# Block with two half-step feed-forwards around HGRN and gated delta-rule branches

A Trainium2 kernel in Tile, and a series of changes to it. Each change is traced through the code, then its result is given.

The kernel keeps 512 tokens of a 1024-wide residual `h` in SBUF, transposed, and runs a half-step gated feed-forward, a mixer, a second half-step feed-forward and a final RMS norm. Dense products split each operand into a high and a low part and sum three TensorE products in PSUM, with weights streamed by DMA into `raw` slots and split into `whi` and `wlo` slots. The mixer runs eight HGRN heads through `h_scores` and `h_out`, then eight pairs of delta-rule heads through `g_qk`, `g_inv` and `g_rec`, and `g_qk` runs up to two pairs ahead. The pool `mp` holds the mixer's tiles in tags with fixed slot counts, and parts of `h` serve as scratch after the residual has been spilled to `hd`. Recorded tile dependencies order the engines, and a slot passes on only after every access to its earlier tile.

## The inputs

The reference program's inputs, by name, type and shape:

~~~text
x: float32 [1, 512, 1024]
ffn1_norm: float32 [1, 1024]
ffn1_w_in: float32 [1, 1024, 5632]
ffn1_w_out: float32 [1, 2816, 1024]
mix_norm: float32 [1, 1024]
w_in: float32 [1, 1024, 12320]
hgrn_lb_logits: float32 [2, 1024]
hgrn_out_norm: float32 [1, 128]
gdn_conv_w: float32 [1, 4, 4096]
gdn_a_log: float32 [1, 16]
gdn_dt_bias: float32 [1, 16]
gdn_out_norm: float32 [1, 128]
w_branch_hgrn: float32 [1, 1024, 1024]
w_branch_gdn: float32 [1, 2048, 1024]
w_out: float32 [1, 1024, 1024]
ffn2_norm: float32 [1, 1024]
ffn2_w_in: float32 [1, 1024, 5632]
ffn2_w_out: float32 [1, 2816, 1024]
final_norm: float32 [1024]
~~~

## The kernel

This version passes the check below.

~~~python
from contextlib import ExitStack
import numpy as np
import concourse.bass as bass
import concourse.tile as tile
from concourse import mybir
F32 = mybir.dt.float32
F32R = mybir.dt.float32r
I32 = mybir.dt.int32
AF = mybir.ActivationFunctionType
ALU = mybir.AluOpType
PSUM = bass.MemoryType.PSUM
DRAM = bass.MemoryType.DRAM
P = 128
T = 512
NT = T // P
D = 1024
KD = D // P
FF = 2816
KF = FF // P
EPS = 1e-6
HH = 8
QH = 8
VH = 16
C_F1, C_MX, C_F2, C_FN, C_HN, C_GN, C_LB, C_CV = 0, 8, 16, 24, 32, 33, 34, 50
C_N = C_CV + 32 * 4
LEVELS = (1, 2, 4, 8, 16)
def body(tc, xT, cst, sqc, hmask, dta, w1a, w2a, wt, wn, wab, wbh, wbg, wo, w1b, w2b, yT, dbg=None):
    nc = tc.nc
    pe, act, dve, pool, sp = nc.tensor, nc.scalar, nc.vector, nc.gpsimd, nc.sync
    ctx = ExitStack()
    cp = ctx.enter_context(tc.tile_pool(name="cp", bufs=1))
    wp = ctx.enter_context(tc.tile_pool(name="wp", bufs=1))
    psd = ctx.enter_context(tc.tile_pool(name="psd", bufs=3, space=PSUM))
    psc = ctx.enter_context(tc.tile_pool(name="psc", bufs=5, space=PSUM))
    dr = ctx.enter_context(tc.tile_pool(name="dr", bufs=1, space=DRAM))
    h = cp.tile([P, KD, T], F32, name="h")
    cs = cp.tile([P, C_N], F32, name="cs")
    act.dma_start(cs, cst)
    for kt in range(KD):
        sp.dma_start(h[:, kt], xT[:, kt])
    sq = cp.tile([P, 3, P], F32, name="sq")
    act.dma_start(sq, sqc)
    ident, tri, strict = sq[:, 0], sq[:, 1], sq[:, 2]
    hm = cp.tile([P, 5, 64], F32, name="hm")
    act.dma_start(hm, hmask[:, 0:5])
    dtab = cp.tile([16, 2], F32, name="dtab")
    act.dma_start(dtab, dta)
    ones = cp.tile([P, P], F32, name="ones")
    dve.memset(ones, 1.0)
    mhalf = cp.tile([P, 16], F32, name="mhalf")
    dve.memset(mhalf, -0.5)
    uh = cp.tile([P, KD, T], F32R, name="uh")
    ul = cp.tile([P, KD, T], F32R, name="ul")
    acc = cp.tile([P, T], F32, name="acc")
    rbc = cp.tile([P, T], F32, name="rbc")
    rcol = cp.tile([P, 4], F32, name="rcol")
    rhalf = cp.tile([P, 4], F32, name="rhalf")
    def slab(src):
        f = src.shape[-1]
        raw = wp.tile([P, 512], F32, tag="raw", name="raw", bufs=3)
        hi = wp.tile([P, 512], F32R, tag="whi", name="whi", bufs=5)
        lo = wp.tile([P, 512], F32R, tag="wlo", name="wlo", bufs=5)
        sp.dma_start(raw[:, :f], src)
        with tc.high_priority():
            act.copy(hi[:, :f], raw[:, :f])
            dve.tensor_tensor(lo[:, :f], raw[:, :f], hi[:, :f].bitcast(F32), op=ALU.subtract)
        return hi, lo
    def mm3(pt, ah, al, bh, bl, first, last):
        pe.matmul(pt, ah, bh, start=first, stop=False)
        pe.matmul(pt, ah, bl, start=False, stop=False)
        pe.matmul(pt, al, bh, start=False, stop=last)
    def dense(src, nk, xs, m=P, pool_=None):
        pt = psd.tile([P, T], F32, tag="mm", name="pmm")
        k = 0
        while k < nk:
            n = min(512 // m, nk - k)
            hi, lo = slab(src[:, k * m:(k + n) * m])
            for i in range(n):
                a, b = xs(k + i)
                mm3(pt[:m], hi[:, i * m:(i + 1) * m], lo[:, i * m:(i + 1) * m], a, b,
                    k + i == 0, k + i == nk - 1)
            k += n
        return pt
    def ux(k):
        return uh[:, k], ul[:, k]
    def prep(kt, c0):
        g = cs[:, c0 + kt:c0 + kt + 1]
        act.activation(uh[:, kt], h[:, kt], AF.Copy, scale=g)
        dve.scalar_tensor_tensor(ul[:, kt], h[:, kt], g, uh[:, kt].bitcast(F32),
                                 op0=ALU.mult, op1=ALU.subtract)
    def sqacc(kt, pl, sq_ta=False):
        if kt == 0:
            act.activation(acc, h[:, kt], AF.Square)
        else:
            s = pl.tile([P, T], F32, tag="ta" if sq_ta else "sqt", name="sqt", bufs=6 if sq_ta else 1)
            act.activation(s, h[:, kt], AF.Square)
            pool.tensor_tensor(acc, acc, s, op=ALU.add)
    def stats(pl):
        pt = psc.tile([P, T], F32, tag="c", name="pst")
        for i in range(NT):
            pe.matmul(pt[:, i:i + 1], acc[:, i * P:(i + 1) * P], ones[:, :1], start=True, stop=True)
        v = pl.tile([P, 4], F32, name="msq", bufs=1)
        dve.tensor_scalar(v, pt[:, :4], 1.0 / D, EPS, op0=ALU.mult, op1=ALU.add)
        pool.tensor_tensor(rcol, v, mhalf[:, :4], op=ALU.pow)
        pb = psc.tile([P, T], F32, tag="c", name="pbc")
        for i in range(NT):
            pe.matmul(pb[:, i * P:(i + 1) * P], rcol[:, i:i + 1].to_broadcast([P, P]), ident,
                      start=True, stop=True)
        act.copy(rbc, pb)
    def ffn(w1, w2, c0, after):
        with tc.tile_pool(name="ff", bufs=1) as fp:
            gh = fp.tile([P, KF, T], F32R, name="gh")
            gl = fp.tile([P, KF, T], F32R, name="gl")
            for j in range(KF):
                pa = dense(w1[j, 0], KD, ux)
                a = fp.tile([P, T], F32, name="fa", bufs=2)
                dve.tensor_tensor(a, pa, rbc, op=ALU.mult)
                pb = dense(w1[j, 1], KD, ux)
                b = fp.tile([P, T], F32, name="fb", bufs=2)
                dve.tensor_tensor(b, pb, rbc, op=ALU.mult)
                act.activation(a, a, AF.Silu)
                dve.tensor_tensor(a, a, b, op=ALU.mult)
                act.copy(gh[:, j], a)
                dve.tensor_tensor(gl[:, j], a, gh[:, j].bitcast(F32), op=ALU.subtract)
            for d in range(KD):
                pt = dense(w2[d], KF, lambda k: (gh[:, k], gl[:, k]))
                dve.scalar_tensor_tensor(h[:, d], pt, 0.5, h[:, d], op0=ALU.mult, op1=ALU.add)
                after(d, fp)
    def nextnorm(c0, spill=None, sq_ta=False):
        def after(d, pl):
            if spill is not None:
                sp.dma_start(spill[d], h[:, d])
            if c0 is not None:
                prep(d, c0)
            sqacc(d, pl, sq_ta)
            if d == KD - 1:
                stats(pl)
        return after
    with tc.tile_pool(name="p0", bufs=1) as p0:
        for kt in range(KD):
            prep(kt, C_F1)
        for kt in range(KD):
            sqacc(kt, p0)
        stats(p0)
    hd = dr.tile([KD, P, T], F32, name="hd")
    ffn(w1a, w2a, C_F1, nextnorm(C_MX, hd))
    if dbg is not None and "h1" in dbg:
        sp.dma_start(dbg["h1"], h)
    with tc.tile_pool(name="mp", bufs=1) as mp:
        mixer(tc, mp, locals())
    if dbg is not None and "h2" in dbg:
        sp.dma_start(dbg["h2"], h)
    ffn(w1b, w2b, C_F2, nextnorm(None))
    with tc.tile_pool(name="fo", bufs=3) as fo:
        for kt in range(KD):
            o = fo.tile([P, T], F32, name="yo")
            dve.scalar_tensor_tensor(o, h[:, kt], cs[:, C_FN + kt:C_FN + kt + 1], rbc,
                                     op0=ALU.mult, op1=ALU.mult)
            sp.dma_start(yT[:, kt], o)
    ctx.close()
def mixer(tc, mp, e):
    nc = tc.nc
    pe, act, dve, pool, sp = nc.tensor, nc.scalar, nc.vector, nc.gpsimd, nc.sync
    cs, ident, tri, strict, hm, ones, mhalf = (e[k] for k in ("cs", "ident", "tri", "strict", "hm", "ones", "mhalf"))
    uh, ul, rbc, rcol, rhalf, h = (e[k] for k in ("uh", "ul", "rbc", "rcol", "rhalf", "h"))
    psc, dr, dense, slab, mm3, ux, hd, dbg = (
        e[k] for k in ("psc", "dr", "dense", "slab", "mm3", "ux", "hd", "dbg"))
    wt, wn, wab, wbh, wbg, wo, dta, psd = (e[k] for k in ("wt", "wn", "wab", "wbh", "wbg", "wo", "dtab", "psd"))
    def ps(name):
        return psc.tile([P, T], F32, tag="c", name=name)
    def v3(ap, a):
        return ap.rearrange("p (a b) -> p a b", a=a)
    def bc(ap, n):
        return ap.unsqueeze(2).to_broadcast([ap.shape[0], ap.shape[1], n])
    def mid(ap, n):
        return ap.unsqueeze(1).to_broadcast([ap.shape[0], n, ap.shape[1]])
    def alloc(tag, bufs):
        def f(name, shape=(P, T), dt=F32):
            return mp.tile(list(shape), dt, tag=tag, name=name, bufs=bufs)
        return f
    ot = alloc("ot", 16)
    ta = alloc("ta", 6)
    tm = alloc("tm", 7)
    places = {}
    for size, names in ((1024, "n2:2 gz:2 fs:1 ut:1"), (512, "kn:3 gm:1 qm:3 gb:2 ln:1 at:4 vb:4 t64:1 on:2"),
                        (256, "ft:1 tp:1 thg:2 x:1 we:1 s:2 w:1"), (128, "jk:1 fm:1"), (64, "sm:3")):
        for it in names.split():
            n, b = it.split(":")
            places[n] = alloc(n, int(b))
    hv = h.rearrange("p (a b) t -> p a (b t)", a=4)
    eye4 = e["hmask"][:, 5:9].rearrange("p a (i c) -> p (a i) c", c=8)
    def natural(i, use):
        sl = [slab(wn[i][:, q * 512:(q + 1) * 512]) for q in range(4)]
        for half in range(2):
            pt = psd.tile([P, T], F32, tag="mm", name="pnat")
            for s in range(2):
                t = 2 * half + s
                o = pt[:, s * 256:(s + 1) * 256]
                for k in range(KD):
                    hi, lo = sl[k // 2]
                    c = slice((k % 2) * 256, (k % 2) * 256 + 256)
                    mm3(o, uh[:, k, t * P:(t + 1) * P], ul[:, k, t * P:(t + 1) * P], hi[:, c], lo[:, c],
                        k == 0, k == KD - 1)
                with tc.high_priority():
                    use(t, o)
    def gate_nat(i, g):
        def use(t, o):
            th = places["thg"]("thg", (P, 256))
            act.activation(th, o, AF.Tanh, scale=rhalf[:, t:t + 1])
            dve.scalar_tensor_tensor(g[:, t], th, 1.0, o, op0=ALU.add, op1=ALU.mult)
        natural(i, use)
        return g
    def normed(src, out):
        pt = dense(src, KD, ux)
        with tc.high_priority():
            dve.tensor_tensor(out, pt, rbc, op=ALU.mult)
    dve.tensor_scalar(rhalf, rcol, 0.5, None, op0=ALU.mult)
    lb0, lb1 = cs[:, C_LB:C_LB + 8], cs[:, C_LB + 8:C_LB + 16]
    lm = mp.tile([P, 6, 8], F32, name="lm")
    dve.tensor_tensor(lm[:, 0], lb0, lb1, op=ALU.max)
    dve.tensor_tensor(lm[:, 1], lb0, lm[:, 0], op=ALU.subtract)
    dve.tensor_tensor(lm[:, 2], lb1, lm[:, 0], op=ALU.subtract)
    act.activation(lm[:, 1:3], lm[:, 1:3], AF.Exp)
    dve.tensor_tensor(lm[:, 3], lm[:, 1], lm[:, 2], op=ALU.add)
    dve.reciprocal(lm[:, 3], lm[:, 3])
    cf = mp.tile([P, 3, 8], F32, name="cf")
    dve.tensor_tensor(lm[:, 4], lm[:, 1], lm[:, 3], op=ALU.mult)
    dve.tensor_tensor(lm[:, 5], lm[:, 2], lm[:, 3], op=ALU.mult)
    dve.tensor_scalar(cf[:, 1], lm[:, 5], 0.5, None, op0=ALU.mult)
    dve.tensor_tensor(cf[:, 0], lm[:, 4], cf[:, 1], op=ALU.add)
    dve.tensor_scalar(cf[:, 2], cf[:, 1], -1.0, None, op0=ALU.mult)
    nat = mp.tile([P, NT, 64], F32, name="nat")
    g_nat = nat[:, :, 0:16]
    beta = nat[:, :, 32:48]
    gx = mp.tile([P, 5, NT, 16], F32, name="gx")
    gam, gend, eg, eend, ek = (gx[:, i] for i in range(5))
    gtd = dr.tile([16, T], F32, name="gtd")
    def decays():
        pab = dense(wab, KD, ux, m=64)
        dt_b, a_log = dta[:, 0:1], dta[:, 1:2]
        ab = h[:64, 0]
        pool.memset(ab, 0.0)
        z = h[:64, 1]
        dve.tensor_tensor(z, pab[:64], rbc[:64], op=ALU.mult)
        z2 = h[:16, 2]
        dve.tensor_scalar(z2, z[:16], dt_b, None, op0=ALU.add)
        w = [h[:16, 3 + i] for i in range(4)]
        dve.scalar_tensor_tensor(w[0], z2, -1.0, z2, op0=ALU.mult, op1=ALU.min)
        act.activation(w[0], w[0], AF.Exp)
        dve.tensor_scalar(w[1], w[0], 1.0, None, op0=ALU.add)
        act.activation(w[2], w[1], AF.Ln)
        dve.scalar_tensor_tensor(w[3], w[1], 1.0, w[0], op0=ALU.subtract, op1=ALU.subtract)
        dve.tensor_tensor(w[2], w[2], w[3], op=ALU.subtract)
        dve.scalar_tensor_tensor(w[2], z2, 0.0, w[2], op0=ALU.max, op1=ALU.add)
        ea = tm("ea", (16, 1))
        act.activation(ea, a_log, AF.Exp)
        dve.tensor_scalar(ab[:16], w[2], ea, -1.0, op0=ALU.mult, op1=ALU.mult)
        act.activation(ab[32:48], z[32:48], AF.Tanh, scale=0.5)
        dve.tensor_scalar(ab[32:48], ab[32:48], 1.0, 0.5, op0=ALU.add, op1=ALU.mult)
        pn = ps("pn")
        for c in range(NT):
            pe.transpose(pn[:, c * 64:(c + 1) * 64], ab[:, c * P:(c + 1) * P], ident[:64, :64])
        act.copy(nat, v3(pn[:, :256], NT))
        pg = ps("pg")
        pe.matmul(pg[:, 0:64], tri, g_nat, start=True, stop=True)
        pe.matmul(pg[:, 64:128], ones, g_nat, start=True, stop=True)
        dve.tensor_copy(gx[:, 0:2], pg[:, :128].rearrange("p (a b c) -> p a b c", a=2, b=NT))
        dve.tensor_tensor(ek, gend, gam, op=ALU.subtract)
        act.activation(eg, gam, AF.Exp)
        act.activation(eend, gend, AF.Exp)
        act.activation(ek, ek, AF.Exp)
        pgt = ps("pgt")
        for c in range(NT):
            pe.matmul(pgt[:16, c * P:(c + 1) * P], g_nat[:, c], tri, start=True, stop=True)
        gt = h[:16, 7]
        dve.tensor_copy(gt, pgt[:16])
        sp.dma_start(gtd, gt)
    def together(*gens):
        gens = list(gens)
        while gens:
            gens = [g for g in gens if next(g, gens) is not gens]
    def h_qf(hd_):
        qs = ta("qs")
        normed(wt[hd_], qs)
        th = ta("th")
        act.activation(th, qs, AF.Tanh, scale=0.5)
        qq = places[("fs", "ut")[hd_ % 2]]("qq", (P, NT, 192))
        dve.scalar_tensor_tensor(qq[:, :, :P], v3(th, NT), 1.0, v3(qs, NT), op0=ALU.add, op1=ALU.mult)
        fs = ta("fs")
        normed(wt[8 + hd_], fs)
        act.activation(fs, fs, AF.Tanh, scale=0.5)
        f = places["at"]("f")
        dve.tensor_scalar(f, fs, cf[:, 1, hd_:hd_ + 1], cf[:, 0, hd_:hd_ + 1], op0=ALU.mult, op1=ALU.add)
        ke = places[("kn", "vb")[hd_ % 2]]("ke")
        dve.tensor_scalar(ke, fs, cf[:, 2, hd_:hd_ + 1], cf[:, 1, hd_:hd_ + 1], op0=ALU.mult, op1=ALU.add)
        return qq, f, ke
    def h_vg(p_):
        v = places["n2"]("v", (P, NT, 256))
        natural(p_, lambda t, o: act.activation(v[:, t], o, AF.Copy, scale=rcol[:, t:t + 1]))
        return v, gate_nat(4 + p_, places["gz"]("hg", (P, NT, 256)))
    def h_scores(hd_, qq, f, ke, res):
        qp = places["gb"]("qp")
        dve.tensor_tensor(v3(qp, NT), qq[:, :, :P], v3(f, NT), op=ALU.mult)
        q4 = qp.rearrange("p (c g b) -> p c g b", c=NT, b=2)
        dve.tensor_copy(qq[:, :, P:192], q4[:, :, :, 1])
        at = places["on"]("ah", (P, NT, P))
        fl = f
        pd = [ps("pd"), ps("pd2")]
        for c in range(NT):
            pe.matmul(pd[c // 2][:, (c % 2) * 192:(c % 2) * 192 + 192], ke[:, c * P:(c + 1) * P], qq[:, c],
                      start=True, stop=True)
        for i in range(2):
            dve.tensor_tensor(at[:, 2 * i:2 * i + 2], v3(pd[i][:, :384], 2)[:, :, :P], mid(ident, 2), op=ALU.mult)
        for li, hh in enumerate((1, 2, 4, 8, 16, 32, 64)):
            n2 = T // (2 * hh)
            av = at.rearrange("p c (g two b) -> p c g two b", two=2, b=hh)
            if hh == 1:
                for i in range(2):
                    dve.copy_predicated(av[:, 2 * i:2 * i + 2, :, 1, 0], mid(hm[:, li].bitcast(I32), 2),
                                        v3(pd[i][:, :384], 2)[:, :, P:192])
            elif hh <= 16:
                pl = ps("pl")
                qv = qp.rearrange("p (c g two b) -> p c g two b", c=NT, two=2, b=hh)
                for c in range(NT):
                    pe.matmul(pl[:, c * 64:(c + 1) * 64], ke[:, c * P:(c + 1) * P], qv[:, c, :, 1],
                              start=True, stop=True)
                for c in range(NT):
                    dve.copy_predicated(av[:, c, :, 1], v3(hm[:, li].bitcast(I32), 64 // hh),
                                        v3(pl[:, c * 64:(c + 1) * 64], 64 // hh))
            else:
                pl = ps("pl")
                for c in range(NT):
                    for b in range(64 // hh):
                        s0 = 2 * b * hh
                        pe.matmul(pl[s0:s0 + hh, c * hh:(c + 1) * hh], ke[:, c * P + s0:c * P + s0 + hh],
                                  qp[:, c * P + s0 + hh:c * P + s0 + 2 * hh], start=True, stop=True)
                for b in range(64 // hh):
                    s0 = 2 * b * hh
                    act.copy(at[s0:s0 + hh, :, s0 + hh:s0 + 2 * hh], v3(pl[s0:s0 + hh, :NT * hh], NT))
            fv = fl.rearrange("p (g two) -> p g two", two=2)
            qv = qp.rearrange("p (g two b) -> p g two b", two=2, b=hh)
            kv = ke.rearrange("p (g two b) -> p g two b", two=2, b=hh)
            dve.tensor_tensor(qv[:, :, 1], qv[:, :, 1], bc(fv[:, :, 0], hh), op=ALU.mult)
            pool.tensor_tensor(kv[:, :, 0], kv[:, :, 0], bc(fv[:, :, 1], hh), op=ALU.mult)
            fn = (places[("x", "we")[hd_ % 2]] if hh == 1 else places[("w", "ft")[hd_ % 2]] if hh == 2 else tm)(f"fl{hh}", (P, n2))
            dve.tensor_tensor(fn, fv[:, :, 0], fv[:, :, 1], op=ALU.mult)
            fl = fn
            yield
        res += [qp, ke, at, fl]
    def h_out(hd_, qp, ke, at, fe, v, g):
        hs = slice((hd_ % 2) * P, (hd_ % 2) * P + P)
        pk = ps("pk")
        for c in range(NT - 1):
            pe.transpose(pk[:, c * P:(c + 1) * P], ke[:, c * P:(c + 1) * P], ident)
        kn = places[("gm", "qm")[hd_ % 2]]("hkn", (P, NT - 1, P))
        act.copy(kn, v3(pk[:, :(NT - 1) * P], NT - 1))
        po = ps("po")
        s = None
        for c in range(NT):
            o = po[:, c * P:(c + 1) * P]
            pe.matmul(o, at[:, c], v[:, c, hs], start=True, stop=c == 0)
            if c > 0:
                pe.matmul(o, qp[:, c * P:(c + 1) * P], s, start=False, stop=True)
            if c < NT - 1:
                pu = ps("pu")
                pe.matmul(pu[:, :P], kn[:, c], v[:, c, hs], start=True, stop=True)
                s2 = places["s"]("hs", (P, P))
                if c == 0:
                    dve.tensor_copy(s2, pu[:, :P])
                else:
                    dve.scalar_tensor_tensor(s2, s, fe[:, c:c + 1], pu[:, :P], op0=ALU.mult, op1=ALU.add)
                s = s2
        ss = tm("hss", (P, NT))
        jk = places["jk"]("hjk", (P, P))
        for c in range(NT):
            act.activation(jk, po[:, c * P:(c + 1) * P], AF.Square, accum_out=ss[:, c:c + 1])
        rho = tm("hrho", (P, NT))
        dve.tensor_scalar(rho, ss, 4.0 / P, 4.0 * EPS * 4.0 * P, op0=ALU.mult, op1=ALU.add)
        pool.tensor_tensor(rho, rho, mhalf[:, :NT], op=ALU.pow)
        dve.tensor_tensor(rho, rho, rcol, op=ALU.mult)
        on = places[("ln", "t64")[hd_ % 2]]("hon", (P, NT, P))
        for c in range(NT):
            dve.scalar_tensor_tensor(on[:, c], po[:, c * P:(c + 1) * P], rho[:, c:c + 1], g[:, c, hs],
                                     op0=ALU.mult, op1=ALU.mult)
        pt = ps("pt")
        for c in range(NT):
            pe.transpose(pt[:, c * P:(c + 1) * P], on[:, c], ident)
        gn = cs[:, C_HN:C_HN + 1]
        oh, ol = ot("ohh", dt=F32R), ot("ohl", dt=F32R)
        act.activation(oh, pt, AF.Copy, scale=gn)
        dve.scalar_tensor_tensor(ol, pt, gn, oh.bitcast(F32), op0=ALU.mult, op1=ALU.subtract)
        return oh, ol
    md = dr.tile([KD, P, T], F32, name="md")
    def conv(i, out, n):
        ci = ta("ci", (P, T + 3))
        pool.memset(ci[:, :3], 0.0)
        normed(wt[16 + i], ci[:, 3:])
        wc = [cs[:, C_CV + 4 * i + j:C_CV + 4 * i + j + 1] for j in range(4)]
        y = ta("cy")
        act.activation(y, ci[:, :T], AF.Copy, scale=wc[0])
        for j in range(1, 4):
            dve.scalar_tensor_tensor(y, ci[:, j:j + T], wc[j], y, op0=ALU.mult, op1=ALU.add)
        th = ta("th")
        act.activation(th, y, AF.Tanh, scale=0.5)
        if n:
            th, y = v3(th, n), v3(y, n)
        dve.scalar_tensor_tensor(out, th, 1.0, y, op0=ALU.add, op1=ALU.mult)
    def g_qk(u):
        st = {}
        kq = st["kq"] = hv[:, u % 3].rearrange("p (c a b) -> p c a b", c=NT, a=2)
        conv(u, kq[:, :, 1], NT)
        conv(8 + u, kq[:, :, 0], NT)
        kn = st["kn"] = places["kn"]("kn", (P, NT, P))
        sm = st["sm"] = places["sm"]("sm", (P, 8, 8))
        for i in range(2):
            pt = ps("ptk")
            for c in range(NT):
                pe.transpose(pt[:, c * P:(c + 1) * P], kq[:, c, i], ident)
            if i == 0:
                act.copy(kn, v3(pt, NT))
            for c in range(NT):
                pc = pt[:, c * P:(c + 1) * P]
                act.activation(pc, pc, AF.Square, accum_out=sm[:, 0, 4 * i + c:4 * i + c + 1])
        hs = slice(2 * u, 2 * u + 2)
        rk = sm[:, 1, 0:4]
        dve.tensor_scalar(rk, sm[:, 0, 0:4], 4.0 * EPS, None, op0=ALU.add)
        pool.tensor_tensor(rk, rk, mhalf[:, :4], op=ALU.pow)
        s8 = lambda i: v3(sm[:, i], NT)
        c2, c3, c1 = st["c2"], st["c3"], st["c1"] = s8(2), s8(3), s8(4)
        dve.scalar_tensor_tensor(c2, beta[:, :, hs], 1.0, bc(rk, 2), op0=ALU.mult, op1=ALU.mult)
        dve.scalar_tensor_tensor(c3, c2, -1.0, bc(rk, 2), op0=ALU.mult, op1=ALU.mult)
        dve.tensor_tensor(c1, c3, eg[:, :, hs], op=ALU.mult)
        dve.tensor_scalar(c2, c2, 0.5, None, op0=ALU.mult)
        gm, qm = places["gm"]("gm", (P, NT, P)), places["qm"]("qm", (P, NT, P))
        for hf in range(2):
            pq = ps("pgq")
            for c in (2 * hf, 2 * hf + 1):
                pe.matmul(pq[:, (c % 2) * 256:(c % 2) * 256 + 256], kq[:, c, 0],
                          kq[:, c].rearrange("p a b -> p (a b)"), start=True, stop=True)
            p4 = pq.rearrange("p (c a b) -> p c a b", c=2, a=2)
            dve.tensor_tensor(gm[:, 2 * hf:2 * hf + 2], p4[:, :, 0], mid(strict, 2), op=ALU.mult)
            dve.tensor_tensor(qm[:, 2 * hf:2 * hf + 2], p4[:, :, 1], mid(tri, 2), op=ALU.mult)
        st["qm"] = qm
        n2 = st["n2"] = places["n2"]("n2", (P, 2, NT, P))
        for i in range(2):
            hd_ = 2 * u + i
            gb = gam_rows(hd_)
            ln = places["ln"]("ln", (P, NT, P))
            for c in range(NT):
                dve.tensor_scalar(ln[:, c], gb[:, c], gam[:, c, hd_:hd_ + 1], 0.0, op0=ALU.subtract, op1=ALU.max)
            act.activation(ln, ln, AF.Exp, scale=-1.0)
            for c in range(NT):
                dve.scalar_tensor_tensor(n2[:, i, c], gm[:, c], c3[:, c, i:i + 1], ln[:, c], op0=ALU.mult, op1=ALU.mult)
        nb = dr.tile([4, 8, 32, 32], F32, name=f"nb{u}")
        nt = dr.tile([4, 4, 8, 32, 8], F32, name=f"nt{u}")
        for b in range(4):
            r = slice(32 * b, 32 * b + 32)
            sp.dma_start(nb[b].rearrange("s i j -> i s j"), n2[r, :, :, r].rearrange("p a c j -> p (a c) j"))
        m = places["fs"]("fs", (P, 32, 32))
        for g in range(4):
            sp.dma_start(m[32 * g:32 * g + 32], nb.rearrange("b s i j -> (b s) i j"))
        t = places["ft"]("ft", (P, 32, 8))
        sp.dma_start(t, eye4)
        for j in range(31):
            n, w = 31 - j, j // 4 + 1
            tv = v3(places["fm"]("fm", (P, 80))[:, :n * w], n)
            pool.tensor_tensor(tv, bc(m[:, j + 1:, j], w), t[:, j:j + 1, :w].to_broadcast([P, n, w]), op=ALU.mult)
            pool.tensor_tensor(t[:, j + 1:, :w], t[:, j + 1:, :w], tv, op=ALU.add)
        sp.dma_start(nt.rearrange("g b s i c -> (g b s) i c"), t)
        tq = places["fs"]("tq", (P, 8, 4, 8))
        for b in range(4):
            for g in range(4):
                sp.dma_start(tq[32 * b:32 * b + 32, :, g], nt[g, b].rearrange("s i c -> i s c"))
        tp = st["tp"] = places["tp"]("tp", (P, 8, 32))
        dve.tensor_copy(tp.rearrange("p s (c g) -> p s c g", g=4), tq.rearrange("p s g c -> p s c g"))
        return st
    def gam_rows(hd_):
        gb = places["gb"]("gb", (P, NT, P))
        sp.dma_start(gb, gtd[hd_:hd_ + 1].rearrange("o (c b) -> o c b", c=NT).to_broadcast([P, NT, P]))
        return gb
    def g_at(u, st):
        at = st["at"] = []
        for i in range(2):
            hd_ = 2 * u + i
            gb = gam_rows(hd_)
            a = places["at"]("at", (P, NT, P))
            for c in range(NT):
                dve.tensor_scalar(a[:, c], gb[:, c], gam[:, c, hd_:hd_ + 1], 0.0, op0=ALU.subtract, op1=ALU.min)
            act.activation(a, a, AF.Exp)
            dve.tensor_tensor(a, st["qm"], a, op=ALU.mult)
            at.append(a)
    def g_v(u, st):
        vb = st["vb"] = [None, None]
        for i in range(2):
            v2 = ta("v2")
            conv(16 + 2 * u + i, v2, 0)
            pt = ps("ptv")
            for c in range(NT):
                pe.transpose(pt[:, c * P:(c + 1) * P], v2[:, c * P:(c + 1) * P], ident)
            vb[i] = places["vb"]("vb", (P, NT, P))
            dve.tensor_tensor(vb[i], v3(pt, NT), bc(st["c2"][:, :, i], P), op=ALU.mult)
        st["gz"] = gate_nat(8 + u, places["gz"]("gz", (P, NT, 256)))
    def g_inv(u, st):
        n2 = st["n2"].rearrange("p a c b -> p (a c) b")
        tp = st["tp"]
        ut = st["ut"] = uts[u % 2]
        for b in range(4):
            r = slice(32 * b, 32 * b + 32)
            dve.transpose(ut[r, :, r], tp[r])
        for b in range(2):
            r = slice(32 * b, 32 * b + 32)
            act.copy(t64[r, :, r], tp[r])
        for hh in (32, 64):
            q = ps("pq1")
            qs = e["acc"]
            rows = [slice(2 * hh * g, 2 * hh * g + hh) for g in range(64 // hh)]
            nxt = [slice(2 * hh * g + hh, 2 * hh * g + 2 * hh) for g in range(64 // hh)]
            for s in range(8):
                for a, b in zip(rows, nxt):
                    pe.matmul(q[a, s * hh:(s + 1) * hh], n2[b, s, a], ut[b, s, b], start=True, stop=True)
            for a in rows:
                act.copy(qs[a, :8 * hh], q[a, :8 * hh])
            q2 = ps("pq2")
            for s in range(8):
                for a, b in zip(rows, nxt):
                    pe.matmul(q2[a, s * hh:(s + 1) * hh], tp[a, s] if hh == 32 else t64[:, s],
                              qs[a, s * hh:(s + 1) * hh], start=True, stop=True)
            for a, b in zip(rows, nxt):
                act.copy(ut[a, :, b], v3(q2[a, :8 * hh], 8))
            if hh == 32:
                dve.transpose(t64[32:64, :, 0:32], ut[0:32, :, 32:64])
    def g_rec(u, st):
        kq, kn, at, vb, ut, gz, sm = (st[k] for k in ("kq", "kn", "at", "vb", "ut", "gz", "sm"))
        s = None
        for c in range(NT):
            if c > 0:
                pk = ps("pks")
                pe.matmul(pk[:, :256], kq[:, c, 0], s, start=True, stop=True)
                pe.matmul(pk[:, 256:], kq[:, c, 1], s, start=True, stop=True)
                x = places["x"]("x", (P, 256))
                for i in range(2):
                    dve.scalar_tensor_tensor(x[:, i * P:(i + 1) * P], pk[:, i * P:(i + 1) * P], st["c1"][:, c, i:i + 1],
                                             vb[i][:, c], op0=ALU.mult, op1=ALU.add)
                xs = [x[:, :P], x[:, P:]]
            else:
                xs = [vb[0][:, c], vb[1][:, c]]
            pw = ps("pw")
            for i in range(2):
                pe.matmul(pw[:, i * P:(i + 1) * P], ut[:, 4 * i + c], xs[i], start=True, stop=True)
            if c < NT - 1:
                we = places["we"]("we", (P, 256))
                for i in range(2):
                    dve.tensor_scalar(we[:, i * P:(i + 1) * P], pw[:, i * P:(i + 1) * P],
                                      ek[:, c, 2 * u + i:2 * u + i + 1], None, op0=ALU.mult)
                pu = ps("pus")
                pe.matmul(pu[:, :256], kn[:, c], we, start=True, stop=True)
                s2 = places["s"]("s", (P, 256))
                if c == 0:
                    dve.tensor_copy(s2, pu[:, :256])
                else:
                    for i in range(2):
                        dve.scalar_tensor_tensor(s2[:, i * P:(i + 1) * P], s[:, i * P:(i + 1) * P],
                                                 eend[:, c, 2 * u + i:2 * u + i + 1], pu[:, i * P:(i + 1) * P],
                                                 op0=ALU.mult, op1=ALU.add)
                s = s2
            w = places["w"]("w", (P, 256))
            act.copy(w, pw[:, :256])
            po = ps("pog")
            for i in range(2):
                pe.matmul(po[:, i * P:(i + 1) * P], at[i][:, c], w[:, i * P:(i + 1) * P], start=True, stop=True)
            for i in range(2):
                act.copy(at[i][:, c], po[:, i * P:(i + 1) * P])
            if c > 0:
                for i in range(2):
                    dve.scalar_tensor_tensor(at[i][:, c], pk[:, 256 + i * P:256 + (i + 1) * P],
                                             eg[:, c, 2 * u + i:2 * u + i + 1], at[i][:, c], op0=ALU.mult, op1=ALU.add)
        jk = places["jk"]("jk", (P, P))
        ss = sm[:, 5]
        rho = sm[:, 6]
        for i in range(2):
            for c in range(NT):
                act.activation(jk, at[i][:, c], AF.Square, accum_out=ss[:, 4 * i + c:4 * i + c + 1])
        dve.tensor_scalar(sm[:, 7, 0:4], sm[:, 0, 4:8], 4.0 * P * EPS, 16.0 * P * EPS * EPS, op0=ALU.mult, op1=ALU.add)
        dve.scalar_tensor_tensor(v3(rho, 2), v3(ss, 2), 4.0 / P, sm[:, 7:8, 0:4].to_broadcast([P, 2, 4]),
                                 op0=ALU.mult, op1=ALU.add)
        pool.tensor_tensor(rho, rho, mhalf[:, :8], op=ALU.pow)
        dve.tensor_tensor(v3(rho, 2), v3(rho, 2), mid(rcol, 2), op=ALU.mult)
        for i in range(2):
            on = places["on"]("on", (P, NT, P))
            for c in range(NT):
                dve.scalar_tensor_tensor(on[:, c], at[i][:, c], rho[:, 4 * i + c:4 * i + c + 1],
                                         gz[:, c, i * P:(i + 1) * P], op0=ALU.mult, op1=ALU.mult)
            pt = ps("pto")
            for c in range(NT):
                pe.transpose(pt[:, c * P:(c + 1) * P], on[:, c], ident)
            og = ot("og")
            act.activation(og, pt, AF.Copy, scale=cs[:, C_GN:C_GN + 1])
            o_g.append(og)
    def tgate(i, place):
        g = place("tg")
        normed(wt[48 + i], g)
        act.activation(g, g, AF.Tanh, scale=0.5)
        return g
    def y_h(d):
        g = ta("yh")
        pt = dense(wbh[d], HH, lambda k: o_h[k])
        with tc.high_priority():
            dve.tensor_copy(g, pt)
        sp.dma_start(md[d], g)
    o_h, o_g = [], []
    hq = [h_qf(0), h_qf(1)]
    hv_ = [h_vg(0)]
    st = [None] * 8
    for p_ in range(4):
        res = [[], []]
        together(*[h_scores(2 * p_ + i, *hq[2 * p_ + i], res[i]) for i in range(2)])
        for i in range(2):
            o_h.append(h_out(2 * p_ + i, *res[i], *hv_[p_]))
        if p_ < 3:
            hq += [h_qf(2 * p_ + 2), h_qf(2 * p_ + 3)]
            hv_.append(h_vg(p_ + 1))
        if p_ == 0:
            decays()
    uts = [places["ut"]("ut", (P, 8, P)), hv[:, 3].rearrange("p (s b) -> p s b", s=8)]
    t64 = places["t64"]("t64", (64, 8, 64))
    for z in (*uts, t64):
        pool.memset(z, 0.0)
    st[0] = g_qk(0)
    g_at(0, st[0])
    g_v(0, st[0])
    for d in range(4):
        y_h(d)
    st[1] = g_qk(1)
    for d in range(4, 8):
        y_h(d)
    for u in range(8):
        g_inv(u, st[u])
        g_rec(u, st[u])
        if u < 7:
            g_at(u + 1, st[u + 1])
        if u < 6:
            st[u + 2] = g_qk(u + 2)
        if u < 7:
            g_v(u + 1, st[u + 1])
    gp = [places[n] for n, b in (("t64", 1), ("kn", 3), ("at", 4), ("gb", 2), ("vb", 4), ("qm", 2)) for _ in range(b)]
    tg = [tgate(d, gp[d]) for d in range(16)]
    if dbg is not None and "og" in dbg:
        for i in range(16):
            sp.dma_start(dbg["og"][:, i], o_g[i])
    for d in range(8):
        mi = ta("mi")
        sp.dma_start(mi, md[d])
        dve.scalar_tensor_tensor(tg[d], tg[d], 1.0, mi, op0=ALU.add, op1=ALU.mult)
    so = []
    for i in range(VH):
        if i < 8:
            a, b = uh[:, i], ul[:, i]
        elif i < 14:
            ab = places[("n2", "n2", "gz", "gz", "fs", "ut")[i - 8]]("sop", (P, 2, T), F32R)
            a, b = ab[:, 0], ab[:, 1]
        else:
            a, b = (places[n]("so" + n, dt=F32R) for n in (("on", "on"), ("gm", "ln"))[i - 14])
        act.copy(a, o_g[i])
        dve.tensor_tensor(b, o_g[i], a.bitcast(F32), op=ALU.subtract)
        so.append((a, b))
    ms = []
    for d in range(8):
        pt = dense(wbg[d], VH, lambda k: so[k])
        g = tg[8 + d]
        dve.scalar_tensor_tensor(g, g, 1.0, pt, op0=ALU.add, op1=ALU.mult)
        dve.tensor_tensor(g, g, tg[d], op=ALU.add)
        if dbg is not None and "m" in dbg:
            sp.dma_start(dbg["m"][:, d], g)
        a, b = ot("mh", dt=F32R), ot("ml", dt=F32R)
        act.copy(a, g)
        dve.tensor_tensor(b, g, a.bitcast(F32), op=ALU.subtract)
        ms.append((a, b))
    for d in range(8):
        hr = ta("hr")
        sp.dma_start(hr, hd[d])
        pt = dense(wo[d], KD, lambda k: ms[k])
        dve.scalar_tensor_tensor(h[:, d], pt, 0.5, hr, op0=ALU.mult, op1=ALU.add)
        e["nextnorm"](C_F2, sq_ta=True)(d, mp)
def _kpn(w):
    return w.reshape(-1, P, w.shape[1]).transpose(1, 0, 2)
def _cols(w):
    k, n = w.shape
    return np.ascontiguousarray(w.reshape(k // P, P, n // P, P).transpose(2, 1, 0, 3)).reshape(n // P, P, k)
def _pairs(w):
    k, n = w.shape
    return np.ascontiguousarray(w.reshape(k // P, P, n // 256, 256).transpose(2, 1, 0, 3)).reshape(n // 256, P, 2 * k)
def layout(i):
    f = {k: np.asarray(v) for k, v in i.items()}
    x = f["x"].reshape(T, D)
    per = lambda v: v.reshape(-1, P).T
    conv = f["gdn_conv_w"][0]
    cst = np.concatenate([
        per(f["ffn1_norm"][0]), per(f["mix_norm"][0]), per(f["ffn2_norm"][0]), per(f["final_norm"]),
        per(f["hgrn_out_norm"][0]), per(f["gdn_out_norm"][0]),
        per(f["hgrn_lb_logits"][0]), per(f["hgrn_lb_logits"][1]),
        conv.reshape(4, 32, P).transpose(2, 1, 0).reshape(P, 128)], axis=1)
    a = np.arange(P)
    sqc = np.stack([np.eye(P), a[:, None] <= a[None, :], a[None, :] < a[:, None]], 1)
    hmask = np.zeros((P, 9, 64))
    for l, hh in enumerate(LEVELS):
        g, b = np.divmod(np.arange(64), hh)
        hmask[:, l] = (a[:, None] >= 2 * hh * g) & (a[:, None] < 2 * hh * g + hh)
    eye4 = np.eye(32).reshape(32, 8, 4).transpose(2, 0, 1)
    hmask[:, 5:] = np.repeat(eye4, 32, axis=0).reshape(P, 4, 64)
    w_in = f["w_in"][0]
    off = np.cumsum([0, 1024, 1024, 1024, 1024, 1024, 1024, 2048, 16, 16, 2048, 1024, 1024])
    part = [w_in[:, off[j]:off[j + 1]] for j in range(12)]
    wt = np.concatenate([_cols(part[j]) for j in (0, 1, 4, 5, 6, 10, 11)])
    wn = np.concatenate([_pairs(part[j]) for j in (2, 3, 9)])
    wab = np.zeros((D, 64), np.float32)
    wab[:, 0:16] = part[7]
    wab[:, 32:48] = part[8]
    def ffn(n):
        wi, wo = f[f"ffn{n}_w_in"][0], f[f"ffn{n}_w_out"][0]
        c = _cols(wi)
        return np.stack([c[:KF], c[KF:]], 1), _cols(wo)
    w1a, w2a = ffn(1)
    w1b, w2b = ffn(2)
    out = dict(
        xT=_kpn(x.T), cst=cst, sqc=sqc, hmask=hmask,
        dta=np.stack([f["gdn_dt_bias"][0], f["gdn_a_log"][0]], 1),
        w1a=w1a, w2a=w2a, wt=wt, wn=wn, wab=_kpn(wab).reshape(P, -1),
        wbh=_cols(f["w_branch_hgrn"][0]), wbg=_cols(f["w_branch_gdn"][0]), wo=_cols(f["w_out"][0]),
        w1b=w1b, w2b=w2b)
    return {k: np.ascontiguousarray(v, dtype=np.float32) for k, v in out.items()}
def kernel(**inputs):
    import concourse.bacc as bacc
    from concourse.bass_utils import run_bass_kernel_spmd
    arrays = layout(inputs)
    nc = bacc.Bacc("TRN2", target_bir_lowering=False, num_devices=1)
    args = [nc.dram_tensor(n, a.shape, F32, kind="ExternalInput").ap() for n, a in arrays.items()]
    args.append(nc.dram_tensor("yT", (P, KD, T), F32, kind="ExternalOutput").ap())
    with tile.TileContext(nc, schedule_with_timeline_sim=True) as tc:
        body(tc, *args)
    r = run_bass_kernel_spmd(nc, [arrays], core_ids=[0])
    y = r.results[0]["yT"]
    return np.ascontiguousarray(y.transpose(2, 1, 0)).reshape(1, T, D)
~~~

## The check

Each version is built for the chip and then run in the instruction-level simulator with its race detector on. The run must end, and the outputs must be finite and agree with the reference within bounds. A version can fail by a data race (a PSUM bank conflict among them), a semaphore race, a deadlock, NaN or inf, wrong values, a read of memory that it has not written, or a refusal by the build. The simulator fills memory that was never written with NaN and refuses most reads of bytes that still belong to an earlier tile. Tile gives a tile its slot at its first write; tiles of one tag take their slots in the order in which the code first writes them, while other ready work may be reordered; a deadlock over slots is found when the kernel is built.

## Change 1, to the kernel above

~~~diff
--- before.py
+++ after.py
@@ -41,8 +41,8 @@
     sq = cp.tile([P, 3, P], F32, name="sq")
     act.dma_start(sq, sqc)
     ident, tri, strict = sq[:, 0], sq[:, 1], sq[:, 2]
-    hm = cp.tile([P, 5, 64], F32, name="hm")
-    act.dma_start(hm, hmask[:, 0:5])
+    hm = cp.tile([P, 9, 64], F32, name="hm")
+    act.dma_start(hm, hmask)
     dtab = cp.tile([16, 2], F32, name="dtab")
     act.dma_start(dtab, dta)
     ones = cp.tile([P, P], F32, name="ones")
@@ -180,15 +180,15 @@
         return f
     ot = alloc("ot", 16)
     ta = alloc("ta", 6)
-    tm = alloc("tm", 7)
+    tm = alloc("tm", 8)
     places = {}
     for size, names in ((1024, "n2:2 gz:2 fs:1 ut:1"), (512, "kn:3 gm:1 qm:3 gb:2 ln:1 at:4 vb:4 t64:1 on:2"),
-                        (256, "ft:1 tp:1 thg:2 x:1 we:1 s:2 w:1"), (128, "jk:1 fm:1"), (64, "sm:3")):
+                        (256, "ft:1 tp:1 thg:2 x:1 we:1 s:2 w:1"), (128, "jk:1 fm:1")):
         for it in names.split():
             n, b = it.split(":")
             places[n] = alloc(n, int(b))
     hv = h.rearrange("p (a b) t -> p a (b t)", a=4)
-    eye4 = e["hmask"][:, 5:9].rearrange("p a (i c) -> p (a i) c", c=8)
+    eye4 = hm[:, 5:9].rearrange("p a (i c) -> p (a i) c", c=8)
     def natural(i, use):
         sl = [slab(wn[i][:, q * 512:(q + 1) * 512]) for q in range(4)]
         for half in range(2):
@@ -272,7 +272,7 @@
         pgt = ps("pgt")
         for c in range(NT):
             pe.matmul(pgt[:16, c * P:(c + 1) * P], g_nat[:, c], tri, start=True, stop=True)
-        gt = h[:16, 7]
+        gt = ta("gt", (16, T))
         dve.tensor_copy(gt, pgt[:16])
         sp.dma_start(gtd, gt)
     def together(*gens):
@@ -411,16 +411,16 @@
         conv(u, kq[:, :, 1], NT)
         conv(8 + u, kq[:, :, 0], NT)
         kn = st["kn"] = places["kn"]("kn", (P, NT, P))
-        sm = st["sm"] = places["sm"]("sm", (P, 8, 8))
+        sm = st["sm"] = tm("sm", (P, 8, 8))
+        jk = places["jk"]("jk", (P, P))
         for i in range(2):
             pt = ps("ptk")
             for c in range(NT):
                 pe.transpose(pt[:, c * P:(c + 1) * P], kq[:, c, i], ident)
+            for c in range(NT):
+                act.activation(jk, pt[:, c * P:(c + 1) * P], AF.Square, accum_out=sm[:, 0, 4 * i + c:4 * i + c + 1])
             if i == 0:
                 act.copy(kn, v3(pt, NT))
-            for c in range(NT):
-                pc = pt[:, c * P:(c + 1) * P]
-                act.activation(pc, pc, AF.Square, accum_out=sm[:, 0, 4 * i + c:4 * i + c + 1])
         hs = slice(2 * u, 2 * u + 2)
         rk = sm[:, 1, 0:4]
         dve.tensor_scalar(rk, sm[:, 0, 0:4], 4.0 * EPS, None, op0=ALU.add)
@@ -460,7 +460,7 @@
         for g in range(4):
             sp.dma_start(m[32 * g:32 * g + 32], nb.rearrange("b s i j -> (b s) i j"))
         t = places["ft"]("ft", (P, 32, 8))
-        sp.dma_start(t, eye4)
+        pool.tensor_copy(t, eye4)
         for j in range(31):
             n, w = 31 - j, j // 4 + 1
             tv = v3(places["fm"]("fm", (P, 80))[:, :n * w], n)
@@ -503,7 +503,10 @@
     def g_inv(u, st):
         n2 = st["n2"].rearrange("p a c b -> p (a c) b")
         tp = st["tp"]
-        ut = st["ut"] = uts[u % 2]
+        ut = st["ut"] = hv[:, 3].rearrange("p (s b) -> p s b", s=8) if u % 2 else places["ut"]("ut", (P, 8, P))
+        pool.memset(ut, 0.0)
+        t64 = places["t64"]("t64", (64, 8, 64))
+        pool.memset(t64, 0.0)
         for b in range(4):
             r = slice(32 * b, 32 * b + 32)
             dve.transpose(ut[r, :, r], tp[r])
@@ -621,10 +624,6 @@
             hv_.append(h_vg(p_ + 1))
         if p_ == 0:
             decays()
-    uts = [places["ut"]("ut", (P, 8, P)), hv[:, 3].rearrange("p (s b) -> p s b", s=8)]
-    t64 = places["t64"]("t64", (64, 8, 64))
-    for z in (*uts, t64):
-        pool.memset(z, 0.0)
     st[0] = g_qk(0)
     g_at(0, st[0])
     g_v(0, st[0])
~~~

The change keeps all nine `hmask` blocks in `hm` and copies `eye4` from there, moves `sm` to `tm` and `gt` to `ta`, squares into `jk`, and allocates and clears `ut` and `t64` inside each `g_inv`. Two things are to be checked: whether every earlier reader of the `ut`, `t64` and `tm` slots finishes before their reuse, and whether `cp`, `wp` and `mp` together fit in SBUF.

The `ut` slot holds head 7's `qq` before `g_inv(0)`, and its last readers are the `pd` matmuls. Each even `g_inv` then writes a tile last read by the `pw` matmuls of the same pair's `g_rec`, ahead of the next even `g_inv`; `hv[:, 3]` serves odd pairs likewise. The `t64` slot passes from head 7's `hon`, read by transposes, to tiles last read by their own `q2` matmuls. In `tm`, every `fl`, `ea`, `hss` and `hrho` has its last use in code before `g_qk(0)`, and at most two `sm` live, because `g_qk(u + 2)` follows `g_rec(u)`. Every reuse waits only on earlier code, `jk` tiles are never read, and `gt` meets no other live `ta` tile.

With tiles padded to 32 bytes, nine-block `hm` makes `cp` 58,496 bytes, and `wp` takes 26,624. `mp` loses 768 for `sm` and gains 256 for the eighth `tm`, giving 127,552. The sum is 212,672. The Trainium skill's page "SBUF — State Buffer" leaves about 224 − 16 KiB, or 212,992, so the pools fit. `eye4` now lies in SBUF, where GpSimd reads it.

Verdict: it passes the check.

Result: the version passed the check.

## Change 2, to the kernel above

~~~diff
--- before.py
+++ after.py
@@ -41,8 +41,8 @@
     sq = cp.tile([P, 3, P], F32, name="sq")
     act.dma_start(sq, sqc)
     ident, tri, strict = sq[:, 0], sq[:, 1], sq[:, 2]
-    hm = cp.tile([P, 5, 64], F32, name="hm")
-    act.dma_start(hm, hmask[:, 0:5])
+    hm = cp.tile([P, 9, 64], F32, name="hm")
+    act.dma_start(hm, hmask)
     dtab = cp.tile([16, 2], F32, name="dtab")
     act.dma_start(dtab, dta)
     ones = cp.tile([P, P], F32, name="ones")
~~~

The change widens `hm` from five blocks of 64 columns to nine and loads the whole of `hmask` into it, leaving every reader as it was. Two things are to be checked: whether the larger `hm` in `cp` still fits in a partition beside `wp` and `mp`, and whether `hm[:, li]` in `h_scores` still selects the mask of its level.

`cp` holds one copy of each tile, padded to 32 bytes per partition: `h`, `uh` and `ul` 49,152, `acc` and `rbc` 4,096, `hm` now 9 × 64 × 4 = 2,304, `sq` 1,536, `cs` 736, `ones` 512 and four small tiles 160. That is 58,496. `wp` has 13 slots of 2,048, or 26,624.

`mp` needs 32,768 for `ot`, 6 × 2,080 for `ta`, 7 × 256 for `tm`, 6 × 4,096, 21 × 2,048 and 9 × 1,024 for the larger `places`, 832 for `jk` and `fm`, 768 for `sm`, and 2,624 for `lm`, `cf`, `nat`, `gx` and `msq`: 128,064. All three total 213,184. The Trainium skill's page "SBUF — State Buffer" leaves 224 KiB less 16 KiB of DMA scratch, which is 212,992. `mp`, opened last, lacks at least 192 bytes.

`layout` puts the five level masks in blocks 0 to 4, so `hm[:, li]` still selects its level, but `mp` cannot be placed.

Verdict: the build refuses it.

Result: the version was refused by the build.

~~~text
ValueError: Not enough space for pool "mp" with 125.0625 kb per partition, max_allocated=0 in MemoryType.SB. There was 124.71875 kb per partition left
  Pool allocated at kernel.py:149
  line 739, in kernel: body(tc, *args)
  line 160, in body: ctx.close()
~~~

## Change 3, to the kernel above

~~~diff
--- before.py
+++ after.py
@@ -460,7 +460,7 @@
         for g in range(4):
             sp.dma_start(m[32 * g:32 * g + 32], nb.rearrange("b s i j -> (b s) i j"))
         t = places["ft"]("ft", (P, 32, 8))
-        sp.dma_start(t, eye4)
+        pool.tensor_copy(t, eye4)
         for j in range(31):
             n, w = 31 - j, j // 4 + 1
             tv = v3(places["fm"]("fm", (P, 80))[:, :n * w], n)
~~~

The change fills `t` in `g_qk` with a `pool.tensor_copy` from `eye4` in place of a DMA on the `sp` queue. Two things are to be checked: whether `t` holds the complete identity pattern before the `j` loop reads it, and whether `eye4`, as defined in `mixer`, lies in a memory that a GpSimd compute instruction can read.

`t` is a tile of (P, 32, 8), and `eye4` is four blocks of 64 columns rearranged to the same 32 × 8. The copy therefore names every element of `t` once. The `j` loop reads and updates `t` on the same engine, and the recorded dependency on `t` puts the copy first. The pattern would be complete before its first read.

`eye4` is `e["hmask"][:, 5:9]` rearranged, and `e` is the `locals()` of `body`. There `hmask` is the argument that `kernel` creates with `nc.dram_tensor(n, a.shape, F32, kind="ExternalInput").ap()`. Only `hmask[:, 0:5]` is loaded into `hm`, so blocks 5 to 8 exist in DRAM alone.

A DMA may name DRAM as its source, but `pool.tensor_copy` is a compute instruction. The Trainium skill's page "GPSIMD Engine Reference" describes its elementwise operands as streamed through the SBUF port shared with VectorE, with no PSUM access. The source operand has no legal memory, and the first call, `st[0] = g_qk(0)`, meets it.

Verdict: the build refuses it.

Result: the version was refused by the build.

~~~text
AssertionError: assertion failed: matches!(ap.space(py)?, MemoryType::SB | MemoryType::PSUM)
  line 739, in kernel: body(tc, *args)
  line 150, in body: mixer(tc, mp, locals())
  line 628, in mixer: st[0] = g_qk(0)
  line 463, in g_qk: pool.tensor_copy(t, eye4)
~~~

## Change 4, on top of change 1

~~~diff
--- before.py
+++ after.py
@@ -180,10 +180,10 @@
         return f
     ot = alloc("ot", 16)
     ta = alloc("ta", 6)
-    tm = alloc("tm", 8)
+    tm = alloc("tm", 7)
     places = {}
     for size, names in ((1024, "n2:2 gz:2 fs:1 ut:1"), (512, "kn:3 gm:1 qm:3 gb:2 ln:1 at:4 vb:4 t64:1 on:2"),
-                        (256, "ft:1 tp:1 thg:2 x:1 we:1 s:2 w:1"), (128, "jk:1 fm:1")):
+                        (256, "ft:1 tp:1 thg:2 x:1 we:1 s:2 w:1"), (128, "jk:1 fm:1"), (64, "sm:3")):
         for it in names.split():
             n, b = it.split(":")
             places[n] = alloc(n, int(b))
@@ -411,7 +411,7 @@
         conv(u, kq[:, :, 1], NT)
         conv(8 + u, kq[:, :, 0], NT)
         kn = st["kn"] = places["kn"]("kn", (P, NT, P))
-        sm = st["sm"] = tm("sm", (P, 8, 8))
+        sm = st["sm"] = places["sm"]("sm", (P, 8, 8))
         jk = places["jk"]("jk", (P, P))
         for i in range(2):
             pt = ps("ptk")
@@ -624,6 +624,10 @@
             hv_.append(h_vg(p_ + 1))
         if p_ == 0:
             decays()
+    uts = [places["ut"]("ut", (P, 8, P)), hv[:, 3].rearrange("p (s b) -> p s b", s=8)]
+    t64 = places["t64"]("t64", (64, 8, 64))
+    for z in (*uts, t64):
+        pool.memset(z, 0.0)
     st[0] = g_qk(0)
     g_at(0, st[0])
     g_v(0, st[0])
~~~

The change returns `sm` to its own three-slot tag, cuts `tm` to seven slots, and again allocates and clears `uts` and `t64` before `g_qk(0)`, while `g_inv` keeps its own tiles. Two things are to be checked: whether `cp`, `wp` and `mp` fit in SBUF with the nine-block `hm`, and whether the early `ut` and `t64` tiles release their slots before `g_inv` writes its own.

`hm` keeps the nine blocks of the version it starts from, 9 × 64 × 4 = 2,304 bytes per partition. With `h`, `uh` and `ul` at 49,152, `acc` and `rbc` at 4,096 and 2,944 for the rest, `cp` takes 58,496. `wp` has 13 slots of 2,048, or 26,624. In `mp`, cutting `tm` from eight 256-byte slots to seven returns 256 bytes, while `sm:3` adds 3 × 256 = 768. Its total rises from 127,552 to 128,064.

The three pools now total 213,184 bytes. A partition offers 224 KiB less 16 KiB of DMA scratch, or about 208 KiB. `mp` opens after `cp` and `wp` and is at least 192 bytes too large for what they leave.

The early `ut` and `t64` tiles are touched only by `pool.memset(z, 0.0)`, since `g_inv` binds its own `ut` and `t64`. Each slot would be released after that clearing, before `g_inv(0)` writes it. Slot order is sound, but `mp` has no room.

Verdict: the build refuses it.

Result: the version was refused by the build.

~~~text
ValueError: Not enough space for pool "mp" with 125.0625 kb per partition, max_allocated=0 in MemoryType.SB. There was 124.71875 kb per partition left
  Pool allocated at kernel.py:149
  line 742, in kernel: body(tc, *args)
  line 160, in body: ctx.close()
~~~

## Change 5, to the kernel above

~~~diff
--- before.py
+++ after.py
@@ -412,15 +412,15 @@
         conv(8 + u, kq[:, :, 0], NT)
         kn = st["kn"] = places["kn"]("kn", (P, NT, P))
         sm = st["sm"] = places["sm"]("sm", (P, 8, 8))
+        jk = places["jk"]("jk", (P, P))
         for i in range(2):
             pt = ps("ptk")
             for c in range(NT):
                 pe.transpose(pt[:, c * P:(c + 1) * P], kq[:, c, i], ident)
+            for c in range(NT):
+                act.activation(jk, pt[:, c * P:(c + 1) * P], AF.Square, accum_out=sm[:, 0, 4 * i + c:4 * i + c + 1])
             if i == 0:
                 act.copy(kn, v3(pt, NT))
-            for c in range(NT):
-                pc = pt[:, c * P:(c + 1) * P]
-                act.activation(pc, pc, AF.Square, accum_out=sm[:, 0, 4 * i + c:4 * i + c + 1])
         hs = slice(2 * u, 2 * u + 2)
         rk = sm[:, 1, 0:4]
         dve.tensor_scalar(rk, sm[:, 0, 0:4], 4.0 * EPS, None, op0=ALU.add)
@@ -503,7 +503,10 @@
     def g_inv(u, st):
         n2 = st["n2"].rearrange("p a c b -> p (a c) b")
         tp = st["tp"]
-        ut = st["ut"] = uts[u % 2]
+        ut = st["ut"] = hv[:, 3].rearrange("p (s b) -> p s b", s=8) if u % 2 else places["ut"]("ut", (P, 8, P))
+        pool.memset(ut, 0.0)
+        t64 = places["t64"]("t64", (64, 8, 64))
+        pool.memset(t64, 0.0)
         for b in range(4):
             r = slice(32 * b, 32 * b + 32)
             dve.transpose(ut[r, :, r], tp[r])
@@ -621,10 +624,6 @@
             hv_.append(h_vg(p_ + 1))
         if p_ == 0:
             decays()
-    uts = [places["ut"]("ut", (P, 8, P)), hv[:, 3].rearrange("p (s b) -> p s b", s=8)]
-    t64 = places["t64"]("t64", (64, 8, 64))
-    for z in (*uts, t64):
-        pool.memset(z, 0.0)
     st[0] = g_qk(0)
     g_at(0, st[0])
     g_v(0, st[0])
~~~

The change sends the squares in `g_qk` to a `jk` tile ahead of the copy into `kn`, and allocates and clears `ut` and `t64` inside each `g_inv` instead of once. Two things are to be checked: whether the single `jk` slot is free at each first write in `g_qk` and `g_rec`, and whether each clearing of `ut`, `hv[:, 3]` and `t64` follows the last read of earlier contents.

`jk` has one 512-byte slot. In `g_qk` a single tile takes all eight squares, which need only the transposes in `pt`; `g_rec` and `h_out` each write their own tile. No instruction reads any of them, and no other `jk` tile is first written between one tile's first and last square, so the slot is free at each new first write. Because the squares no longer overwrite `pt`, the later `act.copy(kn, v3(pt, NT))` still sees the untouched transposes.

Even pairs use the one `ut` slot. Head 7's `qq` leaves it after the `pd` matmuls, and each `ut` tile is last read by the `pw` matmuls of its `g_rec`, traced before the next even `g_inv`. Odd pairs clear `hv[:, 3]`, which is `h[:, 6:8]`: the reads of `w[3]` and `gt` in `decays` and of pair `u - 2` in `g_rec` all stand earlier. The `t64` slot leaves head 7's `hon` after its transposes, and each `t64` tile is last read by the `q2` matmuls of its own `g_inv`. Each `pool.memset` covers its whole region and depends on those earlier readers.

Verdict: it passes the check.

Result: the version passed the check.

## Change 6, on top of change 5

~~~diff
--- before.py
+++ after.py
@@ -41,8 +41,8 @@
     sq = cp.tile([P, 3, P], F32, name="sq")
     act.dma_start(sq, sqc)
     ident, tri, strict = sq[:, 0], sq[:, 1], sq[:, 2]
-    hm = cp.tile([P, 5, 64], F32, name="hm")
-    act.dma_start(hm, hmask[:, 0:5])
+    hm = cp.tile([P, 9, 64], F32, name="hm")
+    act.dma_start(hm, hmask)
     dtab = cp.tile([16, 2], F32, name="dtab")
     act.dma_start(dtab, dta)
     ones = cp.tile([P, P], F32, name="ones")
~~~

The change enlarges `hm` to nine blocks of 64 columns and loads all of `hmask` into it, while `eye4` still comes from `e["hmask"]`. Two things are to be checked: whether the masks that `copy_predicated` takes from `hm[:, li]` keep their positions, and whether the SBUF left by `cp`, `wp` and `mp` covers the added columns.

`layout` writes the level masks to `hmask[:, l]` for `l` 0 to 4 and the identity pattern to blocks 5 to 8. Loading the whole array leaves block `l` at index `l`, and `h_scores` uses `hm[:, li]` only for `hh` 1 to 16, where `li` is 0 to 4. The masks keep their positions.

The larger `hm` occupies 9 × 64 × 4 = 2,304 bytes per partition. With 49,152 for `h`, `uh` and `ul`, 4,096 for `acc` and `rbc` and 2,944 for the rest, `cp` takes 58,496. `wp` takes 13 × 2,048 = 26,624.

`mp` needs 32,768 for `ot`, 6 × 2,080 for `ta`, 7 × 256 for `tm`, 6 × 4,096, 21 × 2,048 and 9 × 1,024 for the larger `places`, 832 for `jk` and `fm`, 768 for `sm` and 2,624 for single tiles: 128,064. The total is 213,184, while 224 KiB less 16 KiB of DMA scratch is 212,992. `mp` misses by at least 192 bytes.

Verdict: the build refuses it.

Result: the version was refused by the build.

~~~text
ValueError: Not enough space for pool "mp" with 125.0625 kb per partition, max_allocated=0 in MemoryType.SB. There was 124.71875 kb per partition left
  Pool allocated at kernel.py:149
  line 738, in kernel: body(tc, *args)
  line 160, in body: ctx.close()
~~~
